# A change to a kernel

A Trainium2 kernel in Tile for eight cores. Each change is traced through the code before it is run; then its result is given, and at the end why.

## The inputs

From the reference program:

~~~python
D_MODEL = 1024
BATCH = 1
SEQ = 1024
DEPTH = 1
D_MIX = D_MODEL
D_ATTN = D_MIX // 2
D_POOL = D_MIX - D_ATTN
N_DIFF_HEADS = 4
DIFF_QK_DIM = D_ATTN // (2 * N_DIFF_HEADS)
DIFF_V_DIM = 2 * DIFF_QK_DIM
POOL_WINDOWS = (2, 4, 8, 16)
N_POOL_GROUPS = len(POOL_WINDOWS)
POOL_GROUP_DIM = D_POOL // N_POOL_GROUPS
D_IN_PROJ = 3 * D_ATTN + D_POOL
N_EXPERTS = 32
TOP_K = 4
D_FF = D_MODEL
SWIGLU_LIMIT = 7.0
SWIGLU_ALPHA = 1.702
Q_BLOCK = 128
MOE_BLOCK = 128
RMS_EPS = 1e-5
kernel_name = "hymba_style_diffattn_pool_moe_block"
_drawn_inputs = setup_float32
def setup_float32(seed: int = 0) -> dict:
    key = jax.random.key(0)
    ks = jax.random.split(key, 24)
    f32 = jnp.float32
    L = DEPTH
    def nrm(k, shape, scale):
        return jax.random.normal(k, shape, f32) * scale
    return {
        "x": nrm(ks[0], (BATCH, SEQ, D_MODEL), 1.0),
        "norm1_g": 1.0 + nrm(ks[1], (L, D_MODEL), 0.02),
        "w_in": nrm(ks[2], (L, D_MODEL, D_IN_PROJ), D_MODEL ** -0.5),
        "lambda_q1": nrm(ks[3], (L, DIFF_QK_DIM), 0.1),
        "lambda_k1": nrm(ks[4], (L, DIFF_QK_DIM), 0.1),
        "lambda_q2": nrm(ks[5], (L, DIFF_QK_DIM), 0.1),
        "lambda_k2": nrm(ks[6], (L, DIFF_QK_DIM), 0.1),
        "subln_g": 1.0 + nrm(ks[7], (L, DIFF_V_DIM), 0.02),
        "w_pool": nrm(ks[8], (L, N_POOL_GROUPS, POOL_GROUP_DIM, POOL_GROUP_DIM), POOL_GROUP_DIM ** -0.5),
        "b_pool": nrm(ks[9], (L, N_POOL_GROUPS, POOL_GROUP_DIM), 0.01),
        "pool_scale": 1.0 + nrm(ks[10], (L, D_POOL), 0.02),
        "w_out": nrm(ks[11], (L, D_MIX, D_MODEL), D_MIX ** -0.5),
        "norm2_g": 1.0 + nrm(ks[12], (L, D_MODEL), 0.02),
        "router_w": nrm(ks[13], (L, D_MODEL, N_EXPERTS), D_MODEL ** -0.5),
        "router_b": nrm(ks[14], (L, N_EXPERTS), 0.01),
        "w_gate": nrm(ks[15], (L, N_EXPERTS, D_MODEL, D_FF), D_MODEL ** -0.5),
        "b_gate": nrm(ks[16], (L, N_EXPERTS, D_FF), 0.01),
        "w_up": nrm(ks[17], (L, N_EXPERTS, D_MODEL, D_FF), D_MODEL ** -0.5),
        "b_up": nrm(ks[18], (L, N_EXPERTS, D_FF), 0.01),
        "w_down": nrm(ks[19], (L, N_EXPERTS, D_FF, D_MODEL), D_FF ** -0.5),
        "b_down": nrm(ks[20], (L, N_EXPERTS, D_MODEL), 0.01),
        "final_g": 1.0 + nrm(ks[21], (D_MODEL,), 0.02),
    }
def setup_float32(seed=0):
    import zlib
    import numpy as np
    out = dict(_drawn_inputs(seed))
    spreads = {}
    factors = {'lambda_q2': 34.365,
     'b_gate': 8.0,
     'b_up': 22.425,
     'b_down': 8.0,
     'final_g': 7.554,
     'b_pool': 2.893}
    for name, (base, spread) in spreads.items():
        noise = np.random.default_rng([zlib.crc32(name.encode()), seed]).standard_normal(out[name].shape)
        drawn = base * np.exp(spread * noise) if base else spread * noise
        out[name] = __import__('jax').numpy.asarray(drawn.astype(out[name].dtype))
    for name, factor in factors.items():
        out[name] = (out[name] * factor).astype(out[name].dtype)
    return out
def setup_inputs():
    return {k: jnp.asarray(v).astype(jnp.bfloat16) for k, v in setup_float32(0).items()}
~~~

## The kernel

This version passes the check below. Parts that the changes do not touch are left out, as marked.

~~~python
import contextlib
import ml_dtypes
import numpy as np
import concourse.bass as bass
from concourse import mybir
BF = mybir.dt.bfloat16
F32 = mybir.dt.float32
I32 = mybir.dt.int32
ALU = mybir.AluOpType
ACTF = mybir.ActivationFunctionType
AX = mybir.AxisListType
GROUPS = [list(range(8))]
CAP = 256
TRASH = 1024
NEG = -30000.0 * 1000.0
def input_shard_spec():
    every = ("core_a", "core_b", "hbm")
    four = ("core_a", "core_b")
    return {
        "w_gate": (None, every, None, None),
        "w_up": (None, every, None, None),
        "w_down": (None, every, None, None),
# ... lines 23 to 28 left out
C_ME, C_TRI, C_ONE, C_IOTA, C_PB = 0, 128, 256, 384, 640
N_COMMON = C_PB + 8 * 4 * 5
D_MO, D_M = 0, 128
N_CORE = 128 + 6 * 128
R_G1, R_G2, R_SG, R_PS, R_BP, R_BG, R_BU, N_ROWS = 0, 8, 16, 17, 18, 32, 64, 96
def _tables():
    q = np.arange(128)
    common = np.zeros((128, N_COMMON), np.float32)
    common[:, C_ME:C_ME + 128] = np.where(q[None, :] <= q[:, None], 0, NEG)
    common[:, C_TRI:C_TRI + 128] = q[:, None] <= q[None, :]
    common[:, C_ONE:C_ONE + 128] = 1
    common[:, C_IOTA:C_IOTA + 256] = np.arange(1, 257)[None]
# ... lines 41 to 46 left out
    for pid in range(8):
        par, w = pid % 2, (2, 4, 8, 16)[pid // 2]
        core[pid, :, D_MO:D_MO + 128] = np.where(2 * q[None, :] + 1 <= 2 * q[:, None] + par, 0, NEG)
        for n, (kpar, off, first) in enumerate(
            ((0, 0, 0), (1, 0, 0), (0, 256, 0), (1, 256, 0), (0, 0, 1), (1, 0, 1))
        ):
# ... lines 53 to 58 left out
def kernel(tc, ins, outs):
# ... lines 60 to 65 left out
    hbuf = nc.dram_tensor("hbuf", [1024 + 256, 1024], BF)
    es = contextlib.ExitStack()
    with es:
        cst = es.enter_context(tc.sbuf_pool(name="cst", bufs=1))
        wp = es.enter_context(tc.sbuf_pool(name="wp", bufs=7))
        mid = es.enter_context(tc.sbuf_pool(name="mid", bufs=1))
        pa_cm = tc.sbuf_pool(name="pa", bufs=1)
        pa = pa_cm.__enter__()
        def after(inst, first):
            tc.add_manual_dep(inst.ins, first.ins.name,
                              mybir.DependencyInfo(mybir.DependencyClass.Sync, mybir.DependencyReason.DATA),
                              reason="bulk loads stay behind the exchanges")
        rows = pa.tile([128, 128], BF, name="rows")
        nc.vector.memset(rows[:], 0.0)
        nc.sync.dma_start(rows[0:8, :], ins["norm1_g"][0].rearrange("(k p) -> k p", p=128))
        identt = cst.tile([128, 128], BF, name="identt")
        nc.scalar.dma_start(identt[:], t_ident[:, :])
        ident = identt[:]
        X = pa.tile([128, 8, 1024], BF, name="X", tag="X")
        W = pa.tile([128, 8, 4, 128], BF, name="W")
        xv = ins["x"][0].rearrange("(j p two) d -> two p j d", two=2, p=128)
        for e in range(2):
            for j in range(4):
                (nc.sync if j % 2 == 0 else nc.scalar).dma_start(X[:, e * 4 + j, :], xv[e, :, j, :])
        def row(r, n, src):
            nc.gpsimd.dma_start(rows[r:r + n, :], src)
        row(R_G2, 8, ins["norm2_g"][0].rearrange("(k p) -> k p", p=128))
# ... lines 93 to 97 left out
        pid = nc.partition_id()
# ... lines 99 to 103 left out
        core = cst.tile([128, N_CORE], BF, name="core")
        nc.sync.dma_start(core[:], t_core[bass.ds(pid * 128, 128), :])
        common = cst.tile([128, N_COMMON], BF, name="common")
        nc.sync.dma_start(common[:], t_common[:, :])
        ones = common[:, C_ONE:C_ONE + 128]
        lamt = cst.tile([128, 4, 64], BF, name="lamt")
        for n, key in enumerate(("lambda_q1", "lambda_k1", "lambda_q2", "lambda_k2")):
            nc.gpsimd.dma_start(lamt[:, n, :], ins[key][:, :].to_broadcast([128, 64]))
        wpool = cst.tile([128, 128], BF, name="wpool")
        nc.gpsimd.dma_start(wpool[:], ins["w_pool"][0, 0])
        xo = mid.tile([128, 1024], BF, name="xo")
# ... lines 115 to 117 left out
        g2b = mid.tile([128, 1024], BF, name="g2b")
        nc.sync.dma_start(g2b[:], ins["norm2_g"][:, :].to_broadcast([128, 1024]))
        rw = mid.tile([128, 8, 32], BF, name="rw")
        nc.sync.dma_start(rw[:], ins["router_w"][0].rearrange("(k p) e -> p k e", p=128))
        rbb = mid.tile([128, 32], BF, name="rbb")
        nc.sync.dma_start(rbb[:], ins["router_b"][:, :].to_broadcast([128, 32]))
        wout = wp.tile([128, 8, 1024], BF, name="wout", tag="w")
# ... lines 125 to 127 left out
        zero = cst.tile([128, 512], BF, name="zero")
        nc.gpsimd.memset(zero[:], 0.0)
        wts = {}
        def plan():
            for e in range(4):
                for kind in "gud":
# ... lines 134 to 138 left out
                    t = wp.tile([128, 8, 1024], BF, name=f"w{kind}{e}", tag="w")
# ... lines 140 to 144 left out
        loader = plan()
        def pieces(n, gate=None):
            for _ in range(n):
                d = next(loader, None)
                if d is not None and gate is not None:
                    after(d, gate)
        fgb = mid.tile([128, 1024], BF, name="fgb")
        nc.sync.dma_start(fgb[:], ins["final_g"][:].unsqueeze(0).to_broadcast([128, 1024]))
        bdn = mid.tile([128, 1024], BF, name="bdn")
# ... lines 154 to 158 left out
        def big(shape, dt, name):
            return ps.tile(shape, dt, name=name, tag="big", bufs=2)
        def one(shape, dt, name):
            return ps.tile(shape, dt, name=name, tag="one", bufs=3)
        mhalf = cst.tile([128, 8], F32, name="mhalf")
        nc.gpsimd.memset(mhalf[:], -0.5)
        def rsqrt(dst, src, n, inv):
            t = cst.tile([128, 8], F32, name="rs_t", bufs=3)
            nc.vector.tensor_scalar(t[:, :n], src, inv, 1e-5, ALU.mult, ALU.add)
            nc.gpsimd.tensor_tensor(dst, t[:, :n], mhalf[:, :n], ALU.pow)
        gp = one([128, 8], BF, "gp")
        nc.tensor.transpose(gp[:], rows[0:8, :], ident[0:8, 0:8])
        g1 = cst.tile([128, 8], F32, name="g1")
        nc.vector.tensor_copy(g1[:], gp[:])
        def junk():
            return pa.tile([128, 1024], BF, name="junk", tag="Em", bufs=4)
        ss = pa.tile([128, 8], F32, name="ss")
        rstd = pa.tile([128, 8], F32, name="rstd")
        hT = pa.tile([128, 2, 8, 512], BF, name="hT")
# ... lines 178 to 197 left out
        KVU = pa.tile([128, 8, 384], BF, name="KVU")
        kT = pa.tile([128, 2, 512], BF, name="kT")
# ... lines 200 to 215 left out
        q0 = pa.tile([128, 512], BF, name="q0")
        q1 = pa.tile([128, 512], BF, name="q1")
# ... lines 218 to 225 left out
        rq = pa.tile([128, 4], F32, name="rq")
        nc.vector.tensor_scalar(rq[:], rstd[:, bass.ds(par * 4, 4)], 0.125, None, ALU.mult)
        nrq = pa.tile([128, 4], F32, name="nrq")
        nc.vector.tensor_scalar(nrq[:], rq[:], -1.0, None, ALU.mult)
        lt = cst.tile([128, 2, 64], F32, name="lt")
        nc.gpsimd.tensor_tensor(lt[:, 0], lamt[:, 0], lamt[:, 1], ALU.mult)
        nc.gpsimd.tensor_tensor(lt[:, 1], lamt[:, 2], lamt[:, 3], ALU.mult)
        ls = cst.tile([128, 2], F32, name="ls")
        nc.vector.tensor_reduce(ls[:], lt[:], AX.X, ALU.add)
        le = cst.tile([128, 2], F32, name="le")
        nc.scalar.activation(le[:], ls[:], ACTF.Exp)
        nlam = cst.tile([128, 1], F32, name="nlam")
        nc.vector.scalar_tensor_tensor(nlam[:], le[:, 1:2], -0.2, le[:, 0:1], ALU.add, ALU.subtract)
        SA = pa.tile([128, 8, 64], BF, name="SA")
        SP = pa.tile([128, 8, 64], BF, name="SP")
        so = pa.tile([128, 4], F32, name="so")
        ro = pa.tile([128, 4], F32, name="ro")
        def projvu(e):
            for j2 in range(2):
                vp = one([128, 2, 256], F32, "vp")
                for jj in range(2):
                    j = 2 * j2 + jj
                    n = e * 4 + j
                    for k in range(8):
                        nc.tensor.matmul(vp[:, jj, :], hT[:, e, k, j * 128:(j + 1) * 128], W[:, k, 2:4, :],
                                         start=k == 0, stop=k == 7)
                    nc.scalar.activation(KVU[:, n, 128:384], vp[:, jj, :], ACTF.Copy, scale=rstd[:, n:n + 1])
        st = {}
        O = ps.tile([128, 4, 128], F32, name="O")
        def scores(i):
            n = (i + 1) * 128
            qs = slice(i * 128, n)
            Es = []
            for m, qm in enumerate((q0, q1)):
                S = big([128, 2, 512], F32, "S")
                for e, mask in enumerate((common[:, C_ME:C_ME + 128], core[:, D_MO:D_MO + 128])):
                    nc.tensor.matmul(S[:, e, 0:n], qm[:, qs], kT[:, e, 0:n], start=True, stop=False)
                    nc.tensor.matmul(S[:, e, qs], ident, mask, start=False, stop=True)
                mx = pa.tile([128, 1], F32, name="mx", bufs=4)
                nc.vector.tensor_reduce(mx[:], S[:, :, 0:n], AX.XY, ALU.max)
                nb = pa.tile([128, 1], F32, name="nb", bufs=4)
                nc.vector.tensor_scalar(nb[:], mx[:], nrq[:, i:i + 1], None, ALU.mult)
                Em = pa.tile([128, 2, 512], BF, name="Em", tag="Em", bufs=4)
                sm = pa.tile([128, 1], F32, name="sm", bufs=6)
                ex_ = nc.scalar.activation(Em[:, :, 0:n], S[:, :, 0:n], ACTF.Exp, bias=nb[:], scale=rq[:, i:i + 1],
                                     accum_out=sm[:])
                r = pa.tile([128, 1], F32, name="r", bufs=6)
                nc.vector.reciprocal(r[:], sm[:])
                Es.append((Em, sm, r))
            (E0, s0, r0), (E1, s1, r1) = Es
            rr = pa.tile([128, 1], F32, name="rr", bufs=4)
            nc.vector.scalar_tensor_tensor(rr[:], r1[:], s0[:], nlam[:], ALU.mult, ALU.mult)
            D = pa.tile([128, 128], BF, name="D", bufs=3)
            nc.vector.tensor_scalar(D[:], ident, rr[:], None, ALU.mult)
            st[i] = (E0, E1, D, r0)
            return ex_
        def av(i):
            n = (i + 1) * 128
            E0, E1, D, r0 = st[i]
            ATs = pa.tile([128, 2, 512], BF, name="ATs", bufs=2)
            for e in range(2):
                AT = one([128, 512], F32, "AT")
                for j in range(i + 1):
                    js = slice(j * 128, (j + 1) * 128)
                    nc.tensor.matmul(AT[:, js], E0[:, e, js], ident, start=True, stop=False)
                    nc.tensor.matmul(AT[:, js], E1[:, e, js], D[:], start=False, stop=True)
                (nc.scalar.copy if e else nc.vector.tensor_copy)(ATs[:, e, 0:n], AT[:, 0:n])
            for e in range(2):
                for j in range(i + 1):
                    nc.tensor.matmul(O[:, i, :], ATs[:, e, j * 128:(j + 1) * 128], KVU[:, e * 4 + j, 128:256],
                                     start=e == 0 and j == 0, stop=e == 1 and j == i)
            nc.scalar.activation(jo[:], O[:, i, :], ACTF.Square, scale=r0[:], accum_out=so[:, i:i + 1])
        jo = pa.tile([128, 128], BF, name="jo")
        def subln(lo, hi):
            rsqrt(ro[:, lo:hi], so[:, lo:hi], hi - lo, 1 / 128)
            OT = one([128, 4, 128], BF, "OT")
            for i in range(lo, hi):
                On = pa.tile([128, 128], BF, name="On", bufs=3)
                nc.vector.tensor_scalar(On[:], O[:, i, :], ro[:, i:i + 1], st[i][3][:], ALU.mult, ALU.mult)
                nc.tensor.transpose(OT[:, i, :], On[:], ident)
            nc.scalar.mul(SA[:, 2 * lo:2 * hi, :], OT[:, lo:hi, :].rearrange("p i (d c) -> p (i d) c", d=2), sg[:])
        def pooling():
            zp = one([128, 4, 128], F32, "zp")
            for i in range(4):
                mm = [(j, c) for j, c in ((i, 4 if i == 0 else 0), (4 + i, 5 if i == 0 else 1))]
                if i:
                    mm += [(i - 1, 2), (3 + i, 3)]
                for t, (j, c) in enumerate(mm):
                    nc.tensor.matmul(zp[:, i, :], KVU[:, j, 256:384], core[:, D_M + c * 128:D_M + (c + 1) * 128],
                                     start=t == 0, stop=t == len(mm) - 1)
            zs = pa.tile([128, 512], BF, name="zs")
            nc.vector.tensor_copy(zs[:], zp[:].rearrange("p a b -> p (a b)"))
            yp = one([128, 512], F32, "yp")
            nc.tensor.matmul(yp[:], wpool[:], zs[:], start=True, stop=True)
            nc.scalar.activation(SP[:], yp[:].rearrange("p (d c) -> p d c", d=8), ACTF.Identity,
                                 bias=pbs[:], scale=psc)
        RB = mid.tile([128, 2, 8, 64], BF, name="RB")
        scores(3)
# ... lines 324 to 326 left out
        cp = one([128, 128], BF, "cp")
        nc.tensor.transpose(cp[:], rows[:], ident)
        cols = cst.tile([128, 128], F32, name="cols")
        nc.vector.tensor_copy(cols[:], cp[:])
        bg = cols[:, R_BG:R_BG + 32]
        bu = cst.tile([128, 32], F32, name="bu")
        nc.gpsimd.tensor_scalar_add(bu[:], cols[:, R_BU:R_BU + 32], 1.0)
        sg = cst.tile([128, 1], F32, name="sg")
        nc.gpsimd.tensor_scalar_mul(sg[:], cols[:, R_SG:R_SG + 1], 0.8)
        psc = cols[:, R_PS:R_PS + 1]
        pbs = cst.tile([128, 1], F32, name="pbs")
        nc.gpsimd.tensor_tensor(pbs[:], psc, cols[:, R_BP:R_BP + 1], ALU.mult)
        av(3)
        scores(1)
        av(2)
        pooling()
        gate = scores(0)
        pieces(3, gate)
        subln(2, 4)
        av(1)
        av(0)
        subln(0, 2)
        with tc.collective(replica_groups=GROUPS, shared_outs=[RB[:]], sems=2) as cc:
            inc_p = cc.remote_dma_broadcast_einops(RB[:, 1], SP[:], remote_sem=cc.sems[0],
                                                   rearrange="R p S c -> S p R c")
            inc_a = cc.remote_dma_broadcast_einops(RB[:, 0], SA[:], remote_sem=cc.sems[1],
                                                   rearrange="R p S c -> S p R c")
            cc.wait_inc(cc.sems[0], inc_p, acquire=[RB[:, 1]])
            op = big([128, 1024], F32, "op")
            for f in (4, 5, 6, 7):
                for half in range(2):
                    hs = slice(half * 512, half * 512 + 512)
                    c = f % 4
                    nc.tensor.matmul(op[:, hs], RB[:, 1, 2 * c:2 * c + 2, :].rearrange("p r c -> p (r c)"),
                                     wout[:, f, hs], start=f == 4, stop=False)
            cc.wait_inc(cc.sems[1], inc_a, acquire=[RB[:, 0]])
        identf = cst.tile([128, 128], F32, name="identf")
        nc.gpsimd.tensor_copy(identf[:], ident)
        rwg = mid.tile([128, 8, 32], F32, name="rwg")
        nc.gpsimd.tensor_tensor(rwg[:], rw[:], cols[:, R_G2:R_G2 + 8].unsqueeze(2).to_broadcast([128, 8, 32]), ALU.mult)
        x1 = mid.tile([128, 1024], F32, name="x1")
        s2 = mid.tile([128, 2], F32, name="s2")
        x1T = pa.tile([128, 8, 128], F32, name="x1T", tag="X")
        for half in range(2):
            hs = slice(half * 512, half * 512 + 512)
            for c in range(4):
                mm = nc.tensor.matmul(op[:, hs], RB[:, 0, 2 * c:2 * c + 2, :].rearrange("p r c -> p (r c)"),
                                         wout[:, c, hs], start=False, stop=c == 3)
                if c == 0:
                    first = mm
            if half == 0:
                pieces(4, first)
            nc.vector.tensor_tensor(x1[:, hs], op[:, hs], xo[:, hs], ALU.add)
            nc.scalar.activation(junk()[:, hs], x1[:, hs], ACTF.Square, scale=1 / 32, accum_out=s2[:, half:half + 1])
            xt = one([128, 4, 128], F32, "xt")
            for k in range(4):
                nc.tensor.transpose(xt[:, k, :], x1[:, half * 512 + k * 128:half * 512 + (k + 1) * 128], identf[:])
            (nc.scalar.copy if half else nc.vector.tensor_copy)(x1T[:, half * 4:half * 4 + 4, :], xt[:])
        t2 = mid.tile([128, 1], F32, name="t2")
        nc.vector.tensor_scalar(t2[:], s2[:, 0:1], s2[:, 1:2], 1e-5, ALU.add, ALU.add)
        r2 = mid.tile([128, 1], F32, name="r2")
        nc.gpsimd.tensor_tensor(r2[:], t2[:], mhalf[:, 0:1], ALU.pow)
        h2 = mid.tile([128, 1024], BF, name="h2")
        for half in range(2):
            hs = slice(half * 512, half * 512 + 512)
            nc.vector.scalar_tensor_tensor(h2[:, hs], x1[:, hs], r2[:], g2b[:, hs], ALU.mult, ALU.mult)
        Gall = mid.tile([128, 8, 32], F32, name="Gall")
        with tc.collective(replica_groups=GROUPS, shared_outs=[hbuf[0:1024, :], Gall[:]], sems=2) as cc:
            inc_h = cc.remote_dma_broadcast_einops(hbuf[0:1024, 0:512], h2[:, 0:512], remote_sem=cc.sems[0],
                                                   repeat="R p n -> S (R p) n")
            lp = one([128, 32], F32, "lp")
            for k in range(8):
                nc.tensor.matmul(lp[:], x1T[:, k, :], rwg[:, k, :], start=k == 0, stop=k == 7)
            lg = mid.tile([128, 32], F32, name="lg")
            nc.vector.scalar_tensor_tensor(lg[:], lp[:], r2[:], rbb[:], ALU.mult, ALU.add)
            v8 = mid.tile([128, 8], F32, name="v8")
            i8 = mid.tile([128, 8], mybir.dt.uint32, name="i8")
            nc.vector.max(v8[:], lg[:])
            nc.vector.max_index(i8[:], v8[:], lg[:])
            nv = mid.tile([128, 1], F32, name="nv")
            nc.vector.tensor_scalar(nv[:], v8[:, 0:1], -1.0, None, ALU.mult)
            ex = mid.tile([128, 4], F32, name="ex")
            es_ = mid.tile([128, 1], F32, name="es_")
            nc.scalar.activation(ex[:], v8[:, 0:4], ACTF.Exp, bias=nv[:], accum_out=es_[:])
            i8f = mid.tile([128, 8], F32, name="i8f")
            nc.vector.tensor_scalar(i8f[:], i8[:], 1.0, None, ALU.add)
            er = mid.tile([128, 1], F32, name="er")
            nc.vector.reciprocal(er[:], es_[:])
            gt = mid.tile([128, 4], F32, name="gt")
            nc.vector.tensor_scalar(gt[:], ex[:], er[:], None, ALU.mult)
            G = mid.tile([128, 32], F32, name="G")
            io32 = common[:, C_IOTA:C_IOTA + 32]
            nc.vector.tensor_scalar(G[:], io32, i8f[:, 0:1], gt[:, 0:1], ALU.is_equal, ALU.mult)
            gk = mid.tile([128, 3, 32], F32, name="gk")
            for k in range(1, 4):
                nc.vector.tensor_scalar(gk[:, k - 1], io32, i8f[:, k:k + 1], gt[:, k:k + 1], ALU.is_equal, ALU.mult)
                nc.vector.tensor_tensor(G[:], G[:], gk[:, k - 1], ALU.add)
            inc_g = cc.remote_dma_broadcast_einops(Gall[:], G[:], remote_sem=cc.sems[1],
                                                   repeat="R p e -> S p R e")
            inc_h += cc.remote_dma_broadcast_einops(hbuf[0:1024, 512:1024], h2[:, 512:1024], remote_sem=cc.sems[0],
                                                    repeat="R p n -> S (R p) n")
            cc.wait_inc(cc.sems[1], inc_g, acquire=[Gall[:]])
            cc.wait_inc(cc.sems[0], inc_h, acquire=[hbuf[0:1024, :]])
        ps_cm.__exit__(None, None, None)
        pa_cm.__exit__(None, None, None)
        mo = es.enter_context(tc.sbuf_pool(name="mo", bufs=1))
        pm = es.enter_context(tc.psum_pool(name="pm", bufs=1))
        Gl = mo.tile([128, 8, 4], F32, name="Gl")
        got = nc.vector.tensor_copy(Gl[:], Gall[:, :, bass.ds(pid * 4, 4)])
        pieces(4, got)
        mask = mo.tile([128, 8, 4], BF, name="mask")
        nc.vector.tensor_scalar(mask[:], Gl[:], 0.0, None, ALU.is_gt)
        R5 = mo.tile([128, 8, 4, 5], BF, name="R5")
        nc.gpsimd.tensor_copy(R5[:].rearrange("p a b c -> p (a b c)"), common[:, C_PB:])
        nc.vector.tensor_copy(R5[:, :, :, 3], Gl[:])
        nc.vector.tensor_tensor(R5[:, :, :, 4], Gl[:], R5[:, :, :, 3], ALU.subtract)
        pp = pm.tile([128, 8, 4], F32, name="pp", tag="s", bufs=1)
        nc.tensor.matmul(pp[:], common[:, C_TRI:C_TRI + 128], mask[:], start=True, stop=False)
        for b in range(7):
            nc.tensor.matmul(pp[:, b + 1:8, :], ones, mask[:, b:b + 1, :].to_broadcast([128, 7 - b, 4]),
                             start=False, stop=b == 6)
        posm = mo.tile([128, 8, 4], F32, name="posm")
        nc.vector.tensor_tensor(posm[:], pp[:], mask[:], ALU.mult)
        ct = pm.tile([128, 4], F32, name="ct", tag="s", bufs=1)
        for b in range(8):
            nc.tensor.matmul(ct[:], ones, mask[:, b, :], start=b == 0, stop=b == 7)
        cnt = mo.tile([128, 4], I32, name="cnt")
        nc.vector.tensor_scalar(cnt[:], ct[:], 32.0, float(CAP), ALU.max, ALU.min)
        iota = common[:, C_IOTA:C_IOTA + CAP]
        toff = mo.tile([128, 2], F32, name="toff")
        nc.gpsimd.iota(toff[:], [[128, 2]], base=TRASH, channel_multiplier=1, allow_small_or_imprecise_dtypes=True)
        idxs, gsl, xgs = {}, {}, {}
        def lists(e):
            Sel = mo.tile([128, 8, CAP], BF, name="Sel", bufs=2)
            for b in range(8):
                nc.vector.tensor_scalar(Sel[:, b, :], iota, posm[:, b, e:e + 1], None, ALU.is_equal)
            lp2 = pm.tile([128, 2, 5], F32, name="lp2", tag="s", bufs=1)
            for t in range(2):
                for b in range(8):
                    pe = nc.tensor.matmul(lp2[:, t, :], Sel[:, b, t * 128:(t + 1) * 128], R5[:, b, e, :],
                                     start=b == 0, stop=b == 7)
            ls2 = mo.tile([128, 2, 5], F32, name="ls2", bufs=4)
            nc.vector.tensor_copy(ls2[:], lp2[:])
            ig = mo.tile([128, 2], I32, name="ig", bufs=4)
            nc.vector.scalar_tensor_tensor(ig[:], ls2[:, :, 1], 128.0, ls2[:, :, 0], ALU.mult, ALU.add)
            xg = []
            for t in range(2):
                g = mo.tile([128, 1024], BF, name="xg", bufs=8)
                last = nc.gpsimd.indirect_dma_start(
                    g[:], None, hbuf[:, :], bass.IndirectOffsetOnAxis(ap=ig[:, t:t + 1], axis=0))
                xg.append(g)
            xgs[e] = xg
            tv = mo.tile([128, 2], F32, name="tv", bufs=4)
            nc.vector.tensor_scalar(tv[:], ls2[:, :, 2], -1.0, 1.0, ALU.mult, ALU.add)
            isx = mo.tile([128, 2], I32, name="isx", bufs=4)
            nc.vector.tensor_tensor(tv[:], tv[:], toff[:], ALU.mult)
            dv = nc.vector.tensor_tensor(isx[:], tv[:], ig[:], ALU.add)
            gs = mo.tile([128, 2], F32, name="gs", bufs=4)
            nc.vector.tensor_tensor(gs[:], ls2[:, :, 3], ls2[:, :, 4], ALU.add)
            nc.vector.tensor_scalar(gs[:], gs[:], 1 / 1.702, None, ALU.mult)
            idxs[e] = isx
            gsl[e] = gs
            return last, pe, dv
        def xpose(e):
            xT = mo.tile([128, 8, CAP], BF, name="xT", bufs=2)
            for t in range(2):
                tp = pm.tile([128, 8, 128], BF, name="tpx", tag="tp", bufs=2)
                for k in range(8):
                    mm = nc.tensor.transpose(tp[:, k, :], xgs[e][t][:, k * 128:(k + 1) * 128], ident)
                nc.scalar.copy(xT[:, 0:4, t * 128:(t + 1) * 128], tp[:, 0:4])
                ev = nc.vector.tensor_copy(xT[:, 4:8, t * 128:(t + 1) * 128], tp[:, 4:8])
            return xT, mm, ev
        work = []
        for w in range(3):
            work.append([mo.tile([128, CAP], BF, name=f"work{w}{c}") for c in "gsu"])
            for t in work[-1]:
                nc.gpsimd.memset(t[:], 0.0)
        yTs = [mo.tile([128, 8, CAP], BF, name=f"yTs{w}") for w in range(2)]
        for t in yTs:
            nc.gpsimd.memset(t[:], 0.0)
        last, pe, dv = lists(0)
        shapes = []
        with tc.issue_after(pe.ins), tc.issue_after(dv.ins):
            for e in range(4):
                srs = []
                for eng in (nc.tensor, nc.vector, nc.scalar):
                    width = eng.value_load(cnt[0:1, e:e + 1], min_val=32, max_val=CAP)
                    sr = eng.shape_register(e)
                    eng.move_shape([sr], [[(1, width)]])
                    srs.append(sr)
                shapes.append(srs)
            last, pe, dv = lists(1)
            last, pe, dv = lists(2)
        pieces(26 - 20, last)
        xT, mm, ev = xpose(0)
        with tc.issue_after(mm.ins), tc.issue_after(ev.ins):
            lists(3)
        for e in range(4):
            sr, srv, sra = shapes[e]
            aT = mo.tile([128, 8, CAP], BF, name="aT", bufs=2)
            for f in range(8):
                fs = slice(f * 128, (f + 1) * 128)
                gu = pm.tile([128, 2, CAP], F32, name="gu", tag="gu", bufs=3)
                for a, kind in enumerate("gu"):
                    for k in range(8):
                        nc.tensor.matmul(gu[:, a, :].shape_from_register(sr), wts[e, kind][:, k, fs],
                                         xT[:, k, :].shape_from_register(sr), start=k == 0, stop=k == 7)
                gm, sl, um = work[f % 3]
                nc.vector.tensor_scalar(gm[:].shape_from_register(srv), gu[:, 0, :].shape_from_register(srv),
                                        bg[:, e * 8 + f:e * 8 + f + 1], 7.0, ALU.add, ALU.min)
                nc.scalar.activation(sl[:].shape_from_register(sra), gm[:].shape_from_register(sra), ACTF.Silu,
                                     scale=1.702)
                nc.vector.tensor_scalar(um[:].shape_from_register(srv), gu[:, 1, :].shape_from_register(srv),
                                        bu[:, e * 8 + f:e * 8 + f + 1], 8.0, ALU.add, ALU.min)
                nc.vector.scalar_tensor_tensor(aT[:, f, :], um[:], -6.0, sl[:], ALU.max, ALU.mult)
            pieces(8)
            nxt = xpose(e + 1)[0] if e < 3 else None
            yT = yTs[e % 2]
            for d in range(8):
                yp = pm.tile([128, CAP], F32, name="yp", tag="y", bufs=2)
                for f in range(8):
                    nc.tensor.matmul(yp[:].shape_from_register(sr), wts[e, "d"][:, f, d * 128:(d + 1) * 128],
                                     aT[:, f, :].shape_from_register(sr), start=f == 0, stop=f == 7)
                if d % 2:
                    nc.vector.tensor_scalar(yT[:, d, :].shape_from_register(srv), yp[:].shape_from_register(srv),
                                            1.0, None, ALU.mult)
                else:
                    nc.scalar.activation(yT[:, d, :].shape_from_register(sra), yp[:].shape_from_register(sra),
                                         ACTF.Copy)
            pieces(4)
            if e == 0:
                    Gb = mid.tile([128, 128], BF, name="Gb")
                    nc.gpsimd.memset(Gb[:], 0.0)
                    nc.gpsimd.tensor_copy(Gb[:, 0:32], G[:])
                    gT = pm.tile([128, 128], BF, name="gT", tag="tp", bufs=2)
                    nc.tensor.transpose(gT[:], Gb[:], ident)
                    gTs = mid.tile([128, 128], BF, name="gTs")
                    nc.scalar.copy(gTs[:], gT[:])
                    for half in range(2):
                        hs = slice(half * 512, half * 512 + 512)
                        bp = pm.tile([128, 512], F32, name="bp", tag="y", bufs=2)
                        nc.tensor.matmul(bp[:], gTs[:], bdn[:, hs], start=True, stop=True)
                        nc.vector.tensor_tensor(x1[:, hs], x1[:, hs], bp[:], ALU.add)
            for t in range(2):
                tp = pm.tile([128, 8, 128], BF, name="tpy", tag="tp", bufs=2)
                for d in range(8):
                    nc.tensor.transpose(tp[:, d, :], yT[:, d, t * 128:(t + 1) * 128], ident)
                yb = mo.tile([128, 1024], BF, name="yb", bufs=4)
                nc.vector.tensor_scalar(yb[:], tp[:].rearrange("p a b -> p (a b)"), gsl[e][:, t:t + 1], None, ALU.mult)
                sc = nc.gpsimd.indirect_dma_start(
                    hbuf[:, :], bass.IndirectOffsetOnAxis(ap=idxs[e][:, t:t + 1], axis=0), yb[:], None,
                    compute_op=ALU.add)
                if t:
                    tc.declare_no_dep(sc.ins, prev.ins, query=mybir.DependencyQuery.ANY, reason="disjoint rows")
                prev = sc
            xT = nxt
        fin = es.enter_context(tc.sbuf_pool(name="fin", bufs=1))
        RY = wp.tile([128, 8, 1024], BF, name="RY", tag="w")
        with tc.collective(replica_groups=GROUPS, shared_outs=[RY[:]], sems=2) as cc:
            incs = [cc.remote_dma_broadcast_einops(RY[:, :, h * 512:h * 512 + 512], hbuf[0:1024, h * 512:h * 512 + 512],
                                                   remote_sem=cc.sems[h], rearrange="R (S p) n -> S p R n")
                    for h in range(2)]
            for h in range(2):
                cc.wait_inc(cc.sems[h], incs[h], acquire=[RY[:, :, h * 512:h * 512 + 512]])
        m8 = fin.tile([128, 128], BF, name="m8")
        nc.vector.tensor_scalar(m8[:], ident, -8.0, None, ALU.mult)
        s3 = fin.tile([128, 2], F32, name="s3")
        jf = fin.tile([128, 1024], BF, name="jf")
        for half in range(2):
            hs = slice(half * 512, half * 512 + 512)
            sp = pm.tile([128, 512], F32, name="sp", tag="y", bufs=2)
            nc.tensor.matmul(sp[:], m8[:], h2[:, hs], start=True, stop=False)
            for r in range(8):
                nc.tensor.matmul(sp[:], ident, RY[:, r, hs], start=False, stop=r == 7)
            nc.vector.tensor_tensor(x1[:, hs], x1[:, hs], sp[:], ALU.add)
            nc.scalar.activation(jf[:, hs], x1[:, hs], ACTF.Square, scale=1 / 32, accum_out=s3[:, half:half + 1])
        t3 = fin.tile([128, 1], F32, name="t3")
        r3 = fin.tile([128, 1], F32, name="r3")
        nc.vector.tensor_scalar(t3[:], s3[:, 0:1], s3[:, 1:2], 1e-5, ALU.add, ALU.add)
        nc.gpsimd.tensor_tensor(r3[:], t3[:], mhalf[:, 0:1], ALU.pow)
        ob = fin.tile([128, 1024], BF, name="ob")
        nc.vector.scalar_tensor_tensor(ob[:], x1[:], r3[:], fgb[:], ALU.mult, ALU.mult)
        OA = wp.tile([128, 8, 1024], BF, name="OA", tag="w")
        ov = out[0].rearrange("(d s two) n -> two s d n", two=2, d=8)
        with tc.collective(replica_groups=GROUPS, shared_outs=[OA[:]], sems=2) as cc:
            incs = [cc.remote_dma_broadcast_einops(OA[h * 64:h * 64 + 64], ob[h * 64:h * 64 + 64],
                                                   remote_sem=cc.sems[h], repeat="R p n -> S p R n")
                    for h in range(2)]
            for h in range(2):
                cc.wait_inc(cc.sems[h], incs[h], acquire=[OA[h * 64:h * 64 + 64]])
        for h in range(2):
            (nc.scalar if h else nc.sync).dma_start(ov[h], OA[h * 64:h * 64 + 64])
~~~

## The check

Each version is built for the chip and then run in the instruction-level simulator with its race detector on. The run must end, and the outputs must be finite and agree with the reference within bounds. A version can fail by a data race, a semaphore race, a deadlock, NaN or inf, wrong values, a read of memory that it has not written, or a refusal by the build. The simulator fills memory that was never written with NaN and refuses most reads of bytes that still belong to an earlier tile. Tile gives a tile its slot at its first write; tiles of one tag take their slots in the order in which the code first writes them, while other ready work may be reordered; a deadlock over slots is found when the kernel is built. The race detector takes semaphore waits and drains, with what follows from them, as order. Queue order serves between TensorE's matmuls and transposes, except in the row-tile case below; on another engine it does not order a compute instruction's write after an earlier compute instruction's read, whatever the distance. It also counts as data races, when nothing orders them, two engines on one PSUM bank and 32-partition quadrant, reads included; two matmuls from different row tiles of one tiling mode into one bank and quadrant; and two Pool instructions in which different Q7 cores both read or both write the same 16 partitions, the cores being counted from each operand's start partition. A wait on an engine's compute instruction covers its earlier compute instructions. Most reads of SBUF or PSUM bytes last written under another tensor's name are refused, padding included.

## Change 1, to the kernel above

~~~diff
--- before.py
+++ after.py
@@ -3,6 +3,8 @@
 import numpy as np
 import concourse.bass as bass
 from concourse import mybir
+from concourse.kernels.custom_comms.operand import get_peer_info
+from concourse.libnrt import PhysicalAddress
 BF = mybir.dt.bfloat16
 F32 = mybir.dt.float32
 I32 = mybir.dt.int32
@@ -303,7 +305,7 @@
                 On = pa.tile([128, 128], BF, name="On", bufs=3)
                 nc.vector.tensor_scalar(On[:], O[:, i, :], ro[:, i:i + 1], st[i][3][:], ALU.mult, ALU.mult)
                 nc.tensor.transpose(OT[:, i, :], On[:], ident)
-            nc.scalar.mul(SA[:, 2 * lo:2 * hi, :], OT[:, lo:hi, :].rearrange("p i (d c) -> p (i d) c", d=2), sg[:])
+            return nc.scalar.mul(SA[:, 2 * lo:2 * hi, :], OT[:, lo:hi, :].rearrange("p i (d c) -> p (i d) c", d=2), sg[:])
         def pooling():
             zp = one([128, 4, 128], F32, "zp")
             for i in range(4):
@@ -342,10 +344,10 @@
         pooling()
         gate = scores(0)
         pieces(3, gate)
-        subln(2, 4)
         av(1)
         av(0)
-        subln(0, 2)
+        subln(2, 4)
+        sa = subln(0, 2)
         with tc.collective(replica_groups=GROUPS, shared_outs=[RB[:]], sems=2) as cc:
             inc_p = cc.remote_dma_broadcast_einops(RB[:, 1], SP[:], remote_sem=cc.sems[0],
                                                    rearrange="R p S c -> S p R c")
@@ -360,6 +362,7 @@
                     nc.tensor.matmul(op[:, hs], RB[:, 1, 2 * c:2 * c + 2, :].rearrange("p r c -> p (r c)"),
                                      wout[:, f, hs], start=f == 4, stop=False)
             cc.wait_inc(cc.sems[1], inc_a, acquire=[RB[:, 0]])
+        pieces(5, sa)
         identf = cst.tile([128, 128], F32, name="identf")
         nc.gpsimd.tensor_copy(identf[:], ident)
         rwg = mid.tile([128, 8, 32], F32, name="rwg")
@@ -374,8 +377,6 @@
                                          wout[:, c, hs], start=False, stop=c == 3)
                 if c == 0:
                     first = mm
-            if half == 0:
-                pieces(4, first)
             nc.vector.tensor_tensor(x1[:, hs], op[:, hs], xo[:, hs], ALU.add)
             nc.scalar.activation(junk()[:, hs], x1[:, hs], ACTF.Square, scale=1 / 32, accum_out=s2[:, half:half + 1])
             xt = one([128, 4, 128], F32, "xt")
@@ -400,27 +401,23 @@
             lg = mid.tile([128, 32], F32, name="lg")
             nc.vector.scalar_tensor_tensor(lg[:], lp[:], r2[:], rbb[:], ALU.mult, ALU.add)
             v8 = mid.tile([128, 8], F32, name="v8")
-            i8 = mid.tile([128, 8], mybir.dt.uint32, name="i8")
             nc.vector.max(v8[:], lg[:])
-            nc.vector.max_index(i8[:], v8[:], lg[:])
             nv = mid.tile([128, 1], F32, name="nv")
             nc.vector.tensor_scalar(nv[:], v8[:, 0:1], -1.0, None, ALU.mult)
-            ex = mid.tile([128, 4], F32, name="ex")
-            es_ = mid.tile([128, 1], F32, name="es_")
-            nc.scalar.activation(ex[:], v8[:, 0:4], ACTF.Exp, bias=nv[:], accum_out=es_[:])
-            i8f = mid.tile([128, 8], F32, name="i8f")
-            nc.vector.tensor_scalar(i8f[:], i8[:], 1.0, None, ALU.add)
+            ex = mid.tile([128, 32], F32, name="ex")
+            exi = nc.scalar.activation(ex[:], lg[:], ACTF.Exp, bias=nv[:])
+            nc.vector.tensor_copy(v8[:, 4:8], v8[:, 0:1].to_broadcast([128, 4]))
+            rest = mid.tile([128, 32], F32, name="rest")
+            nc.vector.match_replace(rest[:], v8[:], lg[:], -3.0e38)
+            G = mid.tile([128, 32], F32, name="G")
+            nc.vector.tensor_tensor(G[:], rest[:], lg[:], ALU.not_equal)
+            nc.vector.tensor_tensor(G[:], G[:], ex[:], ALU.mult)
             er = mid.tile([128, 1], F32, name="er")
-            nc.vector.reciprocal(er[:], es_[:])
-            gt = mid.tile([128, 4], F32, name="gt")
-            nc.vector.tensor_scalar(gt[:], ex[:], er[:], None, ALU.mult)
-            G = mid.tile([128, 32], F32, name="G")
-            io32 = common[:, C_IOTA:C_IOTA + 32]
-            nc.vector.tensor_scalar(G[:], io32, i8f[:, 0:1], gt[:, 0:1], ALU.is_equal, ALU.mult)
-            gk = mid.tile([128, 3, 32], F32, name="gk")
-            for k in range(1, 4):
-                nc.vector.tensor_scalar(gk[:, k - 1], io32, i8f[:, k:k + 1], gt[:, k:k + 1], ALU.is_equal, ALU.mult)
-                nc.vector.tensor_tensor(G[:], G[:], gk[:, k - 1], ALU.add)
+            nc.vector.tensor_reduce(er[:], G[:], AX.X, ALU.add)
+            nc.vector.reciprocal(er[:], er[:])
+            nc.vector.tensor_scalar(G[:], G[:], er[:], None, ALU.mult)
+            with tc.issue_after(exi.ins):
+                nc.scalar.activation(nv[:], nv[:], ACTF.Silu)
             inc_g = cc.remote_dma_broadcast_einops(Gall[:], G[:], remote_sem=cc.sems[1],
                                                    repeat="R p e -> S p R e")
             inc_h += cc.remote_dma_broadcast_einops(hbuf[0:1024, 512:1024], h2[:, 512:1024], remote_sem=cc.sems[0],
@@ -433,7 +430,7 @@
         pm = es.enter_context(tc.psum_pool(name="pm", bufs=1))
         Gl = mo.tile([128, 8, 4], F32, name="Gl")
         got = nc.vector.tensor_copy(Gl[:], Gall[:, :, bass.ds(pid * 4, 4)])
-        pieces(4, got)
+        pieces(2, got)
         mask = mo.tile([128, 8, 4], BF, name="mask")
         nc.vector.tensor_scalar(mask[:], Gl[:], 0.0, None, ALU.is_gt)
         R5 = mo.tile([128, 8, 4, 5], BF, name="R5")
@@ -505,22 +502,33 @@
         for t in yTs:
             nc.gpsimd.memset(t[:], 0.0)
         last, pe, dv = lists(0)
+        pieces(4, last)
         shapes = []
+        def widths(e):
+            srs = []
+            for eng in (nc.tensor, nc.vector, nc.scalar):
+                width = eng.value_load(cnt[0:1, e:e + 1], min_val=32, max_val=CAP)
+                sr = eng.shape_register(e)
+                eng.move_shape([sr], [[(1, width)]])
+                srs.append(sr)
+            shapes.append(srs)
         with tc.issue_after(pe.ins), tc.issue_after(dv.ins):
-            for e in range(4):
-                srs = []
-                for eng in (nc.tensor, nc.vector, nc.scalar):
-                    width = eng.value_load(cnt[0:1, e:e + 1], min_val=32, max_val=CAP)
-                    sr = eng.shape_register(e)
-                    eng.move_shape([sr], [[(1, width)]])
-                    srs.append(sr)
-                shapes.append(srs)
+            widths(0)
             last, pe, dv = lists(1)
+        with tc.issue_after(pe.ins), tc.issue_after(dv.ins):
+            for e in range(1, 4):
+                widths(e)
             last, pe, dv = lists(2)
-        pieces(26 - 20, last)
+        pieces(26 - 9 - 3 - 5 - 2 - 4, last)
         xT, mm, ev = xpose(0)
         with tc.issue_after(mm.ins), tc.issue_after(ev.ins):
             lists(3)
+        scat = {}
+        idx2 = []
+        for part in range(2):
+            t2_ = mo.tile([128, 2], I32, name=f"idx2{part}")
+            nc.vector.tensor_scalar(t2_[:], idxs[3][:], 2, part, ALU.mult, ALU.add)
+            idx2.append(t2_)
         for e in range(4):
             sr, srv, sra = shapes[e]
             aT = mo.tile([128, 8, CAP], BF, name="aT", bufs=2)
@@ -542,17 +550,37 @@
             pieces(8)
             nxt = xpose(e + 1)[0] if e < 3 else None
             yT = yTs[e % 2]
-            for d in range(8):
-                yp = pm.tile([128, CAP], F32, name="yp", tag="y", bufs=2)
-                for f in range(8):
-                    nc.tensor.matmul(yp[:].shape_from_register(sr), wts[e, "d"][:, f, d * 128:(d + 1) * 128],
-                                     aT[:, f, :].shape_from_register(sr), start=f == 0, stop=f == 7)
-                if d % 2:
-                    nc.vector.tensor_scalar(yT[:, d, :].shape_from_register(srv), yp[:].shape_from_register(srv),
-                                            1.0, None, ALU.mult)
-                else:
-                    nc.scalar.activation(yT[:, d, :].shape_from_register(sra), yp[:].shape_from_register(sra),
-                                         ACTF.Copy)
+            parts = 2 if e == 3 else 1
+            for part in range(parts):
+                nd = 8 // parts
+                for d in range(part * nd, part * nd + nd):
+                    yp = pm.tile([128, CAP], F32, name="yp", tag="y", bufs=2)
+                    for f in range(8):
+                        nc.tensor.matmul(yp[:].shape_from_register(sr), wts[e, "d"][:, f, d * 128:(d + 1) * 128],
+                                         aT[:, f, :].shape_from_register(sr), start=f == 0, stop=f == 7)
+                    if d % 2:
+                        nc.vector.tensor_scalar(yT[:, d, :].shape_from_register(srv), yp[:].shape_from_register(srv),
+                                                1.0, None, ALU.mult)
+                    else:
+                        nc.scalar.activation(yT[:, d, :].shape_from_register(sra), yp[:].shape_from_register(sra),
+                                             ACTF.Copy)
+                for t in range(2):
+                    tp = pm.tile([128, nd, 128], BF, name="tpy", tag="tp", bufs=2)
+                    for d in range(nd):
+                        nc.tensor.transpose(tp[:, d, :], yT[:, part * nd + d, t * 128:(t + 1) * 128], ident)
+                    yb = mo.tile([128, nd * 128], BF, name="yb", tag="yb", bufs=4)
+                    nc.vector.tensor_scalar(yb[:], tp[:].rearrange("p a b -> p (a b)"), gsl[e][:, t:t + 1], None, ALU.mult)
+                    rowv = hbuf[:, :] if parts == 1 else hbuf[:, :].rearrange("r (h c) -> (r h) c", h=2)
+                    ixs = idxs[e] if parts == 1 else idx2[part]
+                    sc = nc.gpsimd.indirect_dma_start(
+                        rowv, bass.IndirectOffsetOnAxis(ap=ixs[:, t:t + 1], axis=0), yb[:], None, compute_op=ALU.add)
+                    scat.setdefault((e, part), []).append(sc)
+                    if t:
+                        tc.declare_no_dep(sc.ins, prev.ins, query=mybir.DependencyQuery.ANY, reason="disjoint rows")
+                    prev = sc
+                    if part:
+                        for o in scat[e, 0]:
+                            tc.declare_no_dep(sc.ins, o.ins, query=mybir.DependencyQuery.ANY, reason="disjoint columns")
             pieces(4)
             if e == 0:
                     Gb = mid.tile([128, 128], BF, name="Gb")
@@ -567,25 +595,19 @@
                         bp = pm.tile([128, 512], F32, name="bp", tag="y", bufs=2)
                         nc.tensor.matmul(bp[:], gTs[:], bdn[:, hs], start=True, stop=True)
                         nc.vector.tensor_tensor(x1[:, hs], x1[:, hs], bp[:], ALU.add)
-            for t in range(2):
-                tp = pm.tile([128, 8, 128], BF, name="tpy", tag="tp", bufs=2)
-                for d in range(8):
-                    nc.tensor.transpose(tp[:, d, :], yT[:, d, t * 128:(t + 1) * 128], ident)
-                yb = mo.tile([128, 1024], BF, name="yb", bufs=4)
-                nc.vector.tensor_scalar(yb[:], tp[:].rearrange("p a b -> p (a b)"), gsl[e][:, t:t + 1], None, ALU.mult)
-                sc = nc.gpsimd.indirect_dma_start(
-                    hbuf[:, :], bass.IndirectOffsetOnAxis(ap=idxs[e][:, t:t + 1], axis=0), yb[:], None,
-                    compute_op=ALU.add)
-                if t:
-                    tc.declare_no_dep(sc.ins, prev.ins, query=mybir.DependencyQuery.ANY, reason="disjoint rows")
-                prev = sc
             xT = nxt
         fin = es.enter_context(tc.sbuf_pool(name="fin", bufs=1))
         RY = wp.tile([128, 8, 1024], BF, name="RY", tag="w")
         with tc.collective(replica_groups=GROUPS, shared_outs=[RY[:]], sems=2) as cc:
-            incs = [cc.remote_dma_broadcast_einops(RY[:, :, h * 512:h * 512 + 512], hbuf[0:1024, h * 512:h * 512 + 512],
-                                                   remote_sem=cc.sems[h], rearrange="R (S p) n -> S p R n")
-                    for h in range(2)]
+            incs = []
+            for h in range(2):
+                incs.append(cc.remote_dma_broadcast_einops(
+                    RY[:, :, h * 512:h * 512 + 512], hbuf[0:1024, h * 512:h * 512 + 512],
+                    remote_sem=cc.sems[h], rearrange="R (S p) n -> S p R n"))
+                if h == 0:
+                    send = nc.cur_bb.bb.instructions[-1]
+                    for o in scat[3, 1]:
+                        tc.declare_no_dep(send, o.ins, query=mybir.DependencyQuery.ANY, reason="disjoint columns")
             for h in range(2):
                 cc.wait_inc(cc.sems[h], incs[h], acquire=[RY[:, :, h * 512:h * 512 + 512]])
         m8 = fin.tile([128, 128], BF, name="m8")
@@ -608,11 +630,20 @@
         nc.vector.scalar_tensor_tensor(ob[:], x1[:], r3[:], fgb[:], ALU.mult, ALU.mult)
         OA = wp.tile([128, 8, 1024], BF, name="OA", tag="w")
         ov = out[0].rearrange("(d s two) n -> two s d n", two=2, d=8)
-        with tc.collective(replica_groups=GROUPS, shared_outs=[OA[:]], sems=2) as cc:
-            incs = [cc.remote_dma_broadcast_einops(OA[h * 64:h * 64 + 64], ob[h * 64:h * 64 + 64],
-                                                   remote_sem=cc.sems[h], repeat="R p n -> S p R n")
-                    for h in range(2)]
-            for h in range(2):
-                cc.wait_inc(cc.sems[h], incs[h], acquire=[OA[h * 64:h * 64 + 64]])
+        with tc.collective(replica_groups=GROUPS, shared_outs=[OA[:]], sems=1) as cc:
+            for arm in tc.SwitchCoreId([mybir.EngineType.Pool], n=128):
+                base = arm.logical - arm.logical % 8
+                chip = {pa.to_logical() - base: pa
+                        for pa in (PhysicalAddress(arm.pa.node_id, arm.pa.rid, p) for p in range(8))}
+                peers = [get_peer_info(chip[r], chip[0]) for r in range(1, 8)]
+                rank = arm.logical - base
+                if rank == 0:
+                    cc.wait_entry_barrier(synchronizes=[OA[:]])
+                    nc.gpsimd.tensor_copy(OA[:, 0, :], ob[:])
+                    cc.wait_inc(cc.sems[0], sum(p.peer_dma_mask.bit_count() for p in peers), acquire=[OA[:]])
+                else:
+                    peer = peers[rank - 1]
+                    cc.remote_dma(OA[:, rank, :], ob[:], remote_sem=cc.sems[0], pid=peer.peer_pid,
+                                  routing_id=peer.peer_routing_id, dma_engine_mask=peer.peer_dma_mask)
         for h in range(2):
             (nc.scalar if h else nc.sync).dma_start(ov[h], OA[h * 64:h * 64 + 64])
~~~

### Trace

1. The diff, hunk by hunk.
 - Imports: `get_peer_info`, `PhysicalAddress`.
 - `subln` returns its last ScalarE instruction; `subln(2, 4)` moves behind `av(0)`. Touches PSUM `O`, tag `one`, `SA`.
 - `pieces(5, sa)` replaces `pieces(4, first)`. Tag `w`.
 - Router: `max_index` and the one-hot loop give way to `match_replace`, `rest`, a 32-wide `ex`, and an extra Silu on `nv`.
 - `pieces` counts change; `widths(e)` splits the register loads.
 - `idx2`: two int32 index tiles from `idxs[3]`.
 - Down projection and scatter: expert 3 goes in two column halves. Tags `y`, `tp`, `yb`; DRAM `hbuf`.
 - The first `RY` send drops its dependency on `scat[3, 1]`.
 - The last exchange: `OA` is gathered on rank 0, with one semaphore, in place of a broadcast to all.

2. `subln` order. `O` is `[128, 4, 128]` F32, 2048 bytes, one bank. Does a later `start=True` in `av(1)` or `av(0)` spoil columns 2 and 3, which `subln(2, 4)` now reads afterwards? By the Trainium skill's PSUM page, `first_mm` clears has_written bits over the bank and leaves the data. The groups for i = 3 and 2 have stopped and get no further accumulation, so their sums stay. `so[:, 2:4]` and `st[2]`, `st[3]` are filled by `av` and `scores`; `r` has 6 buffers and holds one of two tiles per trip, 8 in all. Scores run 3, (hidden), 1, 0; i = 3 gives tiles 1 and 2, and i = 0 gives 7 and 8, which need the slots of tiles 1 and 2. `st[3][3]` is `r0`, tile 1, read by `subln(2, 4)`, now written later than `scores(0)`; but it was also later than `scores(0)` before the change (`gate = scores(0)`, then `subln(2, 4)`).

3. That last point needs a second look for a deadlock over slots. With 6 slots, tile 7 would wait for tile 1's reader, which sits behind `scores(0)` in both versions. The reader itself needs `so[:, 2:4]` from `av(3)` and `av(2)`, neither of which needs `scores(0)`. In the new order `subln(2, 4)` calls `rsqrt` on `so[:, 2:4]` and takes an `OT` in tag `one` after the `AT` tiles of `av(1)` and `av(0)`. Tiles of one tag are first written in code order, so `OT` waits for the `AT` of `av(0)`, whose matmuls read `E0` and `E1` of `scores(0)`. Does `scores(0)` then wait on `OT`? Its first `r`, tile 7, replaces tile 1, whose readers are `rr` of i = 3, Square in `av(3)`, and the `On` of `subln(2, 4)` for i = 3. `On` is a `tensor_scalar` on VectorE and needs only `O`, `ro` and `r0`. It does not need `OT`; only the transpose does. `On` has 3 buffers, and i = 2 and 3 take the first two. So `On` can issue ahead, as ready work may be reordered, and tile 7 follows. `ro` uses `rs_t` with 3 buffers, no cycle either. The Em tag (4 slots): tile 7 replaces tile 3, read by `av(2)`, which is earlier. No cycle is shown.

4. `pieces`. The old preload is 20 + 6 = 26; the new last count is 26 − 9 − 3 − 5 − 2 − 4 = 3, again 26. `plan` is partly left out, so its piece size is not used. `sa` is ScalarE work before the exchange and waits on no weight load, so this gate makes no cycle.

5. Router. `v8` holds the 8 largest; `v8[:, 4:8]` becomes the maximum, so `match_replace` seeks the top four and the maximum again. After the maximum is replaced by −3.0e38, the repeats find nothing unless logits tie. `not_equal` gives 1 at four places; times `ex` = exp(lg − max), the sum and reciprocal give the same softmax over four. All F32, all SBUF; each tile is written before it is read. Is the Silu on `nv` a write after `exi`'s read with only queue order? Tile records that WAR along with the edge from `issue_after`; an added NoSync edge is not shown to remove it. `nv` has no later reader.

6. `widths` and `idx2`. `widths(0)` needs only `cnt`; experts 1 to 3 go behind `lists(1)`. All four lists of three are appended before the expert loop. `idxs[3]` is written by `lists(3)` before `idx2`. Largest index: 1024 + 255 = 1279, doubled plus 1 = 2559, exact in fp32; the view has 1280 × 2 = 2560 rows.

7. Scatter. For e = 3, part 0, nd = 4: d = 0..3, columns 0:512, view rows 2i. Part 1: d = 4..7, rows 2i + 1, columns 512:1024. The `yb` of `[128, 512]` shares tag `yb`, sized to the larger tile. `tp` is 1 KiB in a one-bank slot; banks are 1 + 2 + 3 + 2 = 8. Does part 1 lose its order behind expert 2's accumulates? Only edges to `scat[3, 0]` and its twin are dropped; part 0 waits for expert 2 on the same Pool queue before part 1 is issued. Bytes of parts 0 and 1 are disjoint.

8. The `RY` send h = 0 reads columns 0:512 and keeps its dependency on `scat[3, 0]`. `scat[3, 1]` writes columns 512:1024, which it does not read. If `instructions[-1]` is not the DMA, the dependency merely stays.

9. Last exchange. Before: `repeat="R p n -> S p R n"` filled `OA` on each core, with `wait_inc` and acquire on each. Now, per arm:
 rank 0: `nc.gpsimd.tensor_copy(OA[:, 0, :], ob[:])`, then a `wait_inc` for seven peers.
 rank 1: `cc.remote_dma(OA[:, rank, :], ob[:], ...)` with `pid=peer.peer_pid`, where the peer is `get_peer_info(chip[1], chip[0])`, so the bytes land in core 0's `OA[:, 1, :]`. Ranks 4 and 7 likewise fill slices 4 and 7 of core 0.
 On core 0, slices 0 to 7 are all filled and acquired.

10. Who writes `OA` on cores 1 to 7? No arm of theirs writes locally, and no peer aims at them: each destination is `chip[0]`. Yet the last lines stand outside the switch: `(nc.scalar if h else nc.sync).dma_start(ov[h], OA[h * 64:h * 64 + 64])`. So core 1 reads all 8 × 1024 bf16 of each partition of its own `OA`. That tile is number 15 of tag `w` (wout, 12 weights, RY, OA) over 7 slots, so its slot held a weight tile. Those bytes were last written under a weight's name. Does a line skip the DMA on these cores? None printed does; no rank test surrounds it. The gather also leaves them no `wait_inc`.

11. Briefly, senders have no printed `wait_entry_barrier`; whether `remote_dma` waits for core 0's slot itself, the Trainium skill does not say.

12. Weighing. Steps 2 to 8 close. Step 10 follows on every schedule: seven of eight cores read an `OA` that nobody wrote on them, bytes belonging to an earlier weight tile. The simulator should refuse that read before output values are compared. The doubt left is whether the collective's `shared_outs` counts as a write on those cores. The forecast is a refused read of stale memory.

Verdict before the run: it reads memory that it has not written, or goes out of bounds (chance of passing: 27 in 100).

### Result

The version read memory that it had not written, or went out of bounds.

~~~text
concourse.bass_interp.WorkerFailure: Worker process crashed during simulation: 2 (exit code 1), 3 (exit code 1), 4 (exit code 1), 5 (exit code 1), 6 (exit code 1), 7 (exit code 1)
Worker 2 raised RuntimeError: Attempt to read data for sbuf tensor OA_2569 (id: 224) accessed memory that's potentially conflicting with
- wg2_1462 (line 141, id: 193)
(The other workers' errors are in this exception's `raised`, and on stderr.)
~~~

## Trying a fix

Step 10 found this: worker 2 is a rank whose `OA_2569` nobody writes, so its output DMA meets the slot's old `wg2_1462`. Each core's `out` needs all eight slices; guarding the DMA would leave seven outputs unwritten. The `chip[0]`-only gather is the faulty part, so the broadcast returns.

~~~diff
--- before.py
+++ after.py
@@ -631,19 +631,10 @@
         OA = wp.tile([128, 8, 1024], BF, name="OA", tag="w")
         ov = out[0].rearrange("(d s two) n -> two s d n", two=2, d=8)
-        with tc.collective(replica_groups=GROUPS, shared_outs=[OA[:]], sems=1) as cc:
-            for arm in tc.SwitchCoreId([mybir.EngineType.Pool], n=128):
-                base = arm.logical - arm.logical % 8
-                chip = {pa.to_logical() - base: pa
-                        for pa in (PhysicalAddress(arm.pa.node_id, arm.pa.rid, p) for p in range(8))}
-                peers = [get_peer_info(chip[r], chip[0]) for r in range(1, 8)]
-                rank = arm.logical - base
-                if rank == 0:
-                    cc.wait_entry_barrier(synchronizes=[OA[:]])
-                    nc.gpsimd.tensor_copy(OA[:, 0, :], ob[:])
-                    cc.wait_inc(cc.sems[0], sum(p.peer_dma_mask.bit_count() for p in peers), acquire=[OA[:]])
-                else:
-                    peer = peers[rank - 1]
-                    cc.remote_dma(OA[:, rank, :], ob[:], remote_sem=cc.sems[0], pid=peer.peer_pid,
-                                  routing_id=peer.peer_routing_id, dma_engine_mask=peer.peer_dma_mask)
+        with tc.collective(replica_groups=GROUPS, shared_outs=[OA[:]], sems=2) as cc:
+            incs = [cc.remote_dma_broadcast_einops(OA[h * 64:h * 64 + 64], ob[h * 64:h * 64 + 64],
+                                                   remote_sem=cc.sems[h], repeat="R p n -> S p R n")
+                    for h in range(2)]
+            for h in range(2):
+                cc.wait_inc(cc.sems[h], incs[h], acquire=[OA[h * 64:h * 64 + 64]])
         for h in range(2):
             (nc.scalar if h else nc.sync).dma_start(ov[h], OA[h * 64:h * 64 + 64])
~~~

Each core receives all eight slices of both 64-partition halves, and each output DMA waits for the count that acquires its half. The exchange is the one that passed before the change, with two semaphores again and the same `OA` size. The risk left is a race hidden behind the refusal, chiefly in the split scatter of expert 3 or the `RY` send with its dropped edges. Nothing printed shows one, so a pass is likely. Chance of passing: 82 in 100.

The patched version passed the check.

The run confirms that with `OA` filled on each core the check passes; the patched version was not run on a chip. The patch cures the fault but gives up the gather, its single semaphore and its fewer sends. "Each core's `out` needs all eight slices" is not shown by a printed line; it is a guess. Keeping the gather and moving both stores into the `rank == 0` arm, behind its `wait_inc`, is another place to mend. The printed switch covers the Pool engine alone, while the stores are issued from `nc.sync` and `nc.scalar`, so they would have to be issued from Pool or the switch widened.

## Why change 1 failed

For most reads, an output DMA's among them, each core that reads a tile must first receive or write it; this follows from the code and the check's stale-read rule. Before the change, the `repeat="R p n -> S p R n"` broadcast and both acquires covered the unconditional stores on all cores. After it every send aims at `chip[0]`, only rank 0 writes its own slice, and the stores stay unconditional.

On a chip no such refusal exists; those cores would store leftover slot bytes into their own `out` (not run). Whether that harms depends on whether the result is taken from core 0 alone.

The trace in hindsight. The forecast was right, and step 10 decided it. Step 2's count of 8 tiles of `r` agrees with four `scores` calls of two tiles, but its clause that tiles 7 and 8 "need the slots of tiles 1 and 2" is false: they can take any free slots of the tag. Step 3 names a false reader: `rr` of i = 3 reads `r1[:]`, tile 2, and not `r0`, tile 1, so tile 2 is free early, and a slot comes from the free ones, so tile 7 need not wait for tile 1. Its claim that `On` can issue ahead of `av(0)` overlooks that both use the one bank of `O`, where Tile serializes VectorE's read behind the TensorE writes that stand earlier in the code. Its conclusion stands: the version was built and reached the simulator, so there was no deadlock over slots. The result settles step 12's doubt: `shared_outs` does not count as a write on the non-receiving cores. The message lists workers 2 to 7; worker 8 (core 7), which steps 10 and 12 also count, is not among them, and the message does not say why. Step 11's doubt about the senders stays open, since the patched version no longer has those sends. Steps 5 to 8 agree with the pass of the patched version, which keeps their hunks, though no run tested one of them alone. Step 4's sum counts 9 pieces that no printed call takes; they would likely stand in left-out lines.

To carry over. When an all-core broadcast into a tile becomes a gather on one core, check that each core that still reads that tile either receives it or writes it itself before the read. This rule comes from the code and the message.
